# A change to a kernel

A Trainium2 kernel in raw Bass. Each change is traced through the code before it is run; then its result is given, and at the end why.

## The inputs

From the reference program:

~~~python
D_MODEL = 1024
BATCH = 1
SEQ = 256
DEPTH = 1
HEAD_DIM = 64
DIFF_WIDTH = D_MODEL // 2
DIFF_V_DIM = 2 * HEAD_DIM
N_DIFF_HEADS = DIFF_WIDTH // DIFF_V_DIM
MOBA_WIDTH = D_MODEL - DIFF_WIDTH
N_MOBA_HEADS = MOBA_WIDTH // HEAD_DIM
MIX_WIDTH = DIFF_WIDTH + MOBA_WIDTH
DQ_COLS = N_DIFF_HEADS * 2 * HEAD_DIM
DK_COLS = N_DIFF_HEADS * 2 * HEAD_DIM
DV_COLS = N_DIFF_HEADS * DIFF_V_DIM
MQ_COLS = N_MOBA_HEADS * HEAD_DIM
MK_COLS = N_MOBA_HEADS * HEAD_DIM
MV_COLS = N_MOBA_HEADS * HEAD_DIM
IN_WIDTH = DQ_COLS + DK_COLS + DV_COLS + MQ_COLS + MK_COLS + MV_COLS
Q_BLOCK = 128
MOBA_Q_BLOCK = 64
MOBA_BLOCK = 256
MOBA_TOPK = 3
N_BUCKETS = 32
MAX_DISTANCE = 128
N_BIAS_HEADS = N_DIFF_HEADS + N_MOBA_HEADS
N_GROUPS = 4
EXPERTS_PER_GROUP = 8
N_EXPERTS = N_GROUPS * EXPERTS_PER_GROUP
EXPERT_TOPK = 2
EXPERT_FF = D_MODEL // 2
EPS = 1e-6
NEG = -1e30
kernel_name = "hymba_diff_moba_hmoe_block"
_drawn_inputs = setup_inputs
def setup_inputs(seed: int = 0) -> dict:
    key = jax.random.key(seed)
    ks = jax.random.split(key, 24)
    f32 = jnp.float32
    nrm = lambda k, shape, s: jax.random.normal(k, shape, f32) * s
    gain = lambda k, shape: 1.0 + 0.05 * jax.random.normal(k, shape, f32)
    d = D_MODEL
    return {
        "x": nrm(ks[0], (BATCH, SEQ, d), 1.0),
        "c": nrm(ks[1], (BATCH, d), 1.0),
        "w_ada": nrm(ks[2], (DEPTH, d, 6 * d), 0.5 * d ** -0.5),
        "b_ada": nrm(ks[3], (DEPTH, 6 * d), 0.01),
        "pre_mix_gain": gain(ks[4], (DEPTH, d)),
        "post_mix_gain": gain(ks[5], (DEPTH, d)),
        "pre_ffn_gain": gain(ks[6], (DEPTH, d)),
        "post_ffn_gain": gain(ks[7], (DEPTH, d)),
        "w_in": nrm(ks[8], (DEPTH, d, IN_WIDTH), d ** -0.5),
        "lambda_q1": nrm(ks[9], (DEPTH, HEAD_DIM), 0.1),
        "lambda_k1": nrm(ks[10], (DEPTH, HEAD_DIM), 0.1),
        "lambda_q2": nrm(ks[11], (DEPTH, HEAD_DIM), 0.1),
        "lambda_k2": nrm(ks[12], (DEPTH, HEAD_DIM), 0.1),
        "diff_head_gain": gain(ks[13], (DEPTH, DIFF_V_DIM)),
        "w_out": nrm(ks[14], (DEPTH, MIX_WIDTH, d), MIX_WIDTH ** -0.5),
        "rel_bias": nrm(ks[15], (N_BUCKETS, N_BIAS_HEADS), 0.5),
        "w_group": nrm(ks[16], (DEPTH, d, N_GROUPS), d ** -0.5),
        "b_group": nrm(ks[17], (DEPTH, N_GROUPS), 0.01),
        "w_expert": nrm(ks[18], (DEPTH, d, N_EXPERTS), d ** -0.5),
        "b_expert": nrm(ks[19], (DEPTH, N_EXPERTS), 0.01),
        "w_gate": nrm(ks[20], (DEPTH, N_EXPERTS, d, EXPERT_FF), d ** -0.5),
        "w_up": nrm(ks[21], (DEPTH, N_EXPERTS, d, EXPERT_FF), d ** -0.5),
        "w_down": nrm(ks[22], (DEPTH, N_EXPERTS, EXPERT_FF, d), EXPERT_FF ** -0.5),
    }
def setup_inputs(seed=0):
    import zlib
    import numpy as np
    out = dict(_drawn_inputs(seed))
    spreads = {}
    factors = {'post_ffn_gain': 4.15,
     'lambda_q1': 8.0,
     'lambda_k1': 2.767,
     'b_group': 3.262,
     'b_expert': 2.959}
    for name, (base, spread) in spreads.items():
        noise = np.random.default_rng([zlib.crc32(name.encode()), seed]).standard_normal(out[name].shape)
        drawn = base * np.exp(spread * noise) if base else spread * noise
        out[name] = jnp.asarray(drawn.astype(out[name].dtype))
    for name, factor in factors.items():
        out[name] = (out[name] * factor).astype(out[name].dtype)
    return out
~~~

## The kernel

This version passes the check below. Parts that the changes do not touch are left out, as marked.

~~~python
import math
from contextlib import ExitStack
import concourse.bass as bass
from concourse import mybir
P = 128
SEQ, D = 256, 1024
TT = SEQ // P
DC = D // P
HEAD = 64
N_DIFF, N_MOBA = 4, 8
N_BIAS = N_DIFF + N_MOBA
PAIRS = N_DIFF + N_MOBA // 2
N_BUCKETS, MAX_DISTANCE = 32, 128
N_GROUPS, PER_GROUP = 4, 8
N_EXPERTS = N_GROUPS * PER_GROUP
FF = D // 2
FC = FF // P
EPS, NEG = 1e-6, -1e30
LAMBDA_INIT = 0.8 - 0.6 * math.exp(-0.3 * 0)
UW = 2048
# ... lines 21 to 23 left out
HALF = 512
UPE = 6
UPT = 2 * UPE
SLOTS = 64
PASSES = SEQ // SLOTS
TURNS = N_EXPERTS // 2
# ... lines 30 to 48 left out
UNIT_AT = {u: n for n, u in enumerate(UNITS)}
ADA_ORDER = [u for u in UNITS if u[0] == "ada"]
# ... lines 51 to 68 left out
def build(nc, x, c, w_ada, b_ada, pre_mix_gain, post_mix_gain, pre_ffn_gain, post_ffn_gain, w_in,
# ... lines 70 to 72 left out
    ALU, ACT, AX = mybir.AluOpType, mybir.ActivationFunctionType, mybir.AxisListType
    ctx = ExitStack()
    with ctx:
        def sb(name, shape, dt=f32, at=ctx):
            return at.enter_context(nc.sbuf_tensor(name, shape, dt))
        def sem(name):
            return ctx.enter_context(nc.semaphore(name))
        W = [sb(f"W{slot}", [P, UW]) for slot in range(RING)]
        X = sb("X", [P, TT, D])
        Hn = sb("Hn", [P, TT, D])
        G2 = sb("G2", [P, D])
        ident = sb("ident", [P, P])
        ones = sb("ones", [P, P])
        ident16 = sb("ident16", [P, P], bf16)
        slot_no = sb("slot_no", [P, SLOTS])
        num32 = sb("num32", [P, TT, N_EXPERTS])
        gcols = sb("gcols", [P, DC])
        scol = sb("scol", [P, DC])
        shcol = sb("shcol", [P, DC])
        cS = sb("cS", [P, DC])
# ... lines 93 to 99 stand in the diff
        posm = PG[:, :, 0, :].rearrange("p e t -> p t e")
        def gates(part):
            return PG[:, 0:N_EXPERTS, 1 + part, :].rearrange("p e t -> p t e")
        cur = sb("cur", [P, 2, 2, TT])
        cur16 = sb("cur16", [P, 2, 2, 3, TT], bf16)
# ... lines 105 to 112 stand in the diff
        toe = sb("toe", [P, N_BIAS, SEQ], at=early)
        S = sb("S", [P, 2, 2, 3 * P], at=early)
        PT = sb("PT", [P, 2, 3 * P], at=early)
        tabT = sb("tabT", [N_BIAS, N_BUCKETS], at=early)
# ... lines 117 to 122 stand in the diff
        cR, gainR = PT[0:DC, 1, 0:P], PT[0:DC, 1, P:2 * P]
        scaleR, shiftR = PT[0:DC, 1, 2 * P:3 * P], PT[0:DC, 0, 2 * P:3 * P]
# ... lines 125 to 143 stand in the diff
        ACC = PS[:, 4:8, :].rearrange("p (t n) f -> p t (n f)", t=TT)
        line_dram = nc.dram_tensor("line_dram", [N_BIAS, 3 * P], f32).ap()
        unit_in = [sem(f"unit_in{s}") for s in range(RING)]
        own_in = {v: sem(f"own_in{v}") for v in TWO_HOMES}
        ada_used, first_used, win_used = sem("ada_used"), sem("first_used"), sem("win_used")
# ... lines 149 to 154 left out
        c_in, ada_b_in, ada_b_rest, pre_gain_in, gain_in, tab_in, lam_in = (
            sem(n) for n in ("c_in", "ada_b_in", "ada_b_rest", "pre_gain_in", "gain_in", "tab_in", "lam_in"))
        router_in, hgain_in, line_out, toe_in = (sem(n) for n in ("router_in", "hgain_in", "line_out", "toe_in"))
        mod_zero, rest_zero, consts, table_set, pool_step = (sem(n) for n in ("mod_zero", "rest_zero", "consts", "table_set", "pool_step"))
        c_silu, mod_mm, mod_row = (sem(n) for n in ("c_silu", "mod_mm", "mod_row"))
        stat_sq, stat_std, stat_inv = sem("stat_sq"), sem("stat_std"), sem("stat_inv")
        h_ready, hT_mm, hT_ready = sem("h_ready"), sem("hT_mm"), sem("hT_ready")
        proj_ready, lam_sum, lam_exp, lam_ready = (sem(n) for n in ("proj_ready", "lam_sum", "lam_exp", "lam_ready"))
        score_mm, score_read, negmax, exp_ready, prob_ready = (sem(n) for n in ("score_mm", "score_read", "negmax", "exp_ready", "prob_ready"))
        pt_mm, pt_ready, pv_mm, y_ready = (sem(n) for n in ("pt_mm", "pt_ready", "pv_mm", "y_ready"))
        sq_mm, rms_ready, inv_rms, diag_ready, rms_mm, ydiff_ready = (
            sem(n) for n in ("sq_mm", "rms_ready", "inv_rms", "diag_ready", "rms_mm", "ydiff_ready"))
        out_mm, x2_ready, logit_mm, dve_step = (sem(n) for n in ("out_mm", "x2_ready", "logit_mm", "dve_step"))
        group_sub, group_exp, pair_sub, pair_exp = (sem(n) for n in ("group_sub", "group_exp", "pair_sub", "pair_exp"))
        gate_turned = sem("gate_turned")
        wout_used = sem("wout_used")
        out_half, y_sq, y_sum, h_half = sem("out_half"), sem("y_sq"), sem("y_sum"), sem("h_half")
        first_onehot, gates_ready, pg_filled = (sem(n) for n in ("first_onehot", "gates_ready", "pg_filled"))
        routed, pos_mm, placed = (sem(n) for n in ("routed", "pos_mm", "placed"))
        unit_used = [sem("even_used"), sem("odd_used")]
# ... lines 175 to 182 stand in the diff
        cur_ready, pass_shift, final_row, stored = sem("cur_ready"), sem("pass_shift"), sem("final_row"), sem("stored")
        final_scaled = sem("final_scaled")
        gained, warm = sem("gained"), sem("warm")
# ... lines 186 to 204 left out
        def more_passes(eng, most, one_pass, p=1):
# ... lines 206 to 247 left out
        def _(sp):
# ... lines 249 to 281 left out
            def fetch(v, odd, e, p=0):
                sp.dma_start(home(odd, v, p)[:], unit_source(e, v // 2)).then_inc(landing(odd, v, p), 16)
            def ready_at_first(v, odd):
                if not in_own(odd, v, 0):
                    wait_reader(BASE + v - RING)
                elif not odd:
# ... lines 288 to 298 stand in the diff
                user = turn - (2 if v in TWO_HOMES else 1)
                sp.wait_ge(unit_used[v % 2], UPE * user + v // 2 + 1)
# ... lines 301 to 329 left out
            for part in range(2 * TT):
                t, cols = part // 2, slice(part % 2 * 512, part % 2 * 512 + 512)
# ... lines 332 to 335 left out
        def _(pool):
            def on_all(row, n):
                return bass.AP(row.tensor, row.offset, [[0, P], [1, n]])
            nc.gpsimd.memset(ones[:], 1.0).then_inc(pool_step, 1)
            nc.gpsimd.memset(epsb[:], EPS).then_inc(consts, 1)
            pool.wait_ge(pool_step, 1)
            nc.gpsimd.affine_select(out=ident[:], in_=ones[:], compare_op=ALU.is_equal, fill=0.0, base=0,
# ... lines 343 to 349 stand in the diff
            nc.gpsimd.memset(S[:, 0, 0, 0:2 * P], 0.0).then_inc(bank_zero, 1)
            nc.gpsimd.memset(MOD[:, 2 * D:], 0.0).then_inc(rest_zero, 1)
            nc.gpsimd.memset(line[:], NEG).then_inc(pool_step, 1)
            pool.wait_ge(pool_step, 2)
            pool.wait_ge(tab_in, 16)
            spread = buckets()
# ... lines 356 to 358 left out
            pool.wait_ge(table_set, len(spread))
# ... lines 360 to 362 left out
            pool.dma_start(toe[:], bass.AP(line_dram.tensor, 0, [[1, P], [3 * P, N_BIAS], [1, SEQ]])).then_inc(toe_in, 16)
# ... lines 364 to 378 stand in the diff
            nc.gpsimd.memset(PG[:, :, 1:4, :], 0.0).then_inc(pg_filled, 1)
            pool.wait_ge(inv_rms, 1)
            n = N_DIFF * TT
# ... lines 382 to 394 stand in the diff
                pool.wait_ge(cur_ready, m)
# ... lines 396 to 404 left out
            def one_pass(p):
                at = TURNS * p
# ... lines 407 to 429 left out
        def _(act):
# ... lines 431 to 519 left out
            transposed(4)
# ... lines 521 to 557 stand in the diff
            def half_root(n, count):
                act.wait_ge(y_sum, count)
                nc.scalar.activation(st[:, n:n + 1], st[:, n:n + 1], ACT.Sqrt, bias=epsb[:], scale=1.0 / D).then_inc(stat_std, 1)
            act.wait_ge(out_mm, 1)
            root_mean(2, OUT[:, 0, :], sq)
            act.wait_ge(x2_ready, 1)
            root_mean(3, X[:, 0, :], sq)
# ... lines 565 to 591 stand in the diff
                    act.wait_ge(scat_mm, TURNS * p)
                def output_high(buf, units):
                    both_used(act, units)
                    nc.scalar.mul(YH[:], PS[:, 2:4, :].rearrange("p b f -> p (b f)"),
# ... lines 596 to 603 stand in the diff
                    both_used(act, n * UPE + 4)
                    nc.scalar.copy(GU[:, FF:2 * FF], PS[:, 1, :]).then_inc(gu_read, 1)
# ... lines 606 to 654 left out
        def _(dve):
            steps = [0]
            def link(ins):
                steps[0] += 1
                ins.then_inc(dve_step, 1)
                dve.wait_ge(dve_step, steps[0])
# ... lines 661 to 770 left out
            nc.vector.reciprocal(st[:, 56:64], st[:, 56:64]).then_inc(inv_rms, 1)
            def scale_diff(half):
                dve.wait_ge(rms_mm, half + 1)
                yd = qkT[:, 2 * half:2 * half + 2, :].rearrange("p h t -> p (h t)")
# ... lines 775 to 792 stand in the diff
                dve.wait_ge(y_sq, n - 3)
                dve.wait_ge(stat_sq, n + 1)
                a = 16 + 2 * (n - 4)
                nc.vector.tensor_tensor(st[:, n:n + 1], st[:, a:a + 1], st[:, a + 1:a + 2], ALU.add).then_inc(y_sum, 1)
            def scaled_out(half):
                dve.wait_ge(stat_sq if half else y_sq, 5 if half else 1)
                cols = row_half(half)
# ... lines 800 to 802 left out
            link(scaled_out(1))
            inverse(4)
            dve.wait_ge(stat_inv, 5)
            for half in range(2):
# ... lines 807 to 857 stand in the diff
            link(nc.vector.tensor_reduce(m2, R[7], AX.X, ALU.max))
            nc.vector.tensor_tensor(d, m2, m1, ALU.subtract).then_inc(pair_sub, 1)
            o2 = first_of(R[7], m2, 8, N_EXPERTS)
            nc.vector.tensor_tensor(m16[:], o1, o2, ALU.add).then_inc(routed, 1)
            dve.wait_ge(pg_filled, 1)
# ... lines 863 to 870 stand in the diff
            nc.vector.tensor_reduce(maxcnt[:], PS[0:1, 1, 64:64 + N_EXPERTS], AX.X, ALU.max).then_inc(placed, 1)
            def gate_parts():
                dve.wait_ge(group_exp, 1)
                link(nc.vector.tensor_reduce(gw, g4(0), AX.X, ALU.add))
# ... lines 875 to 890 left out
            def one_pass(p):
# ... lines 892 to 899 left out
                def last_output(half, done):
                    cols = slice(half * FF, (half + 1) * FF)
# ... lines 902 to 905 left out
                    nc.vector.scalar_tensor_tensor(YL[:, cols], PS[:, 2 + half, :], gcol[:, 1:2], YH[:, cols].bitcast(f32),
                                                   ALU.mult, ALU.subtract).then_inc(yl_ready if half else yl_half, 1)
                def tokens(n, begun):
# ... lines 909 to 915 stand in the diff
                    nc.vector.tensor_tensor(HT[:].rearrange("p k s -> p (k s)"), SG[:].rearrange("p k s -> p (k s)"),
                                            PS[:, 1, :], ALU.mult).then_inc(hid_ready, 1)
# ... lines 918 to 935 left out
            most = most_tokens(dve)
# ... lines 937 to 942 stand in the diff
            dve.wait_ge(final_scaled, 1)
            for t in range(TT):
                inverse(6 + t)
                dve.wait_ge(stat_inv, 7 + t)
                for half in range(2):
                    cols = slice(half * 512, half * 512 + 512)
                    nc.vector.scalar_tensor_tensor(Hn[:, t, cols], Hn[:, t, cols], st[:, 54 + t:55 + t], X[:, t, cols],
                                                   ALU.mult, ALU.add).then_inc(final_row, 1)
        @block.tensor
        def _(pe):
# ... lines 953 to 959 stand in the diff
                last.then_inc(mod_mm, 1)
            def mod_parts(a):
                return [MOD[:, a * D + 512 * b:a * D + 512 * b + 512] for b in range(2)]
# ... lines 963 to 967 left out
            def transpose_h(t, before_h, bank):
                pe.wait_ge(h_ready, before_h + t + 1)
                for half in range(2):
                    for k in range(4):
                        last = nc.tensor.transpose(PS[:, bank + 2 * t + half, k * P:(k + 1) * P],
                                                   Hn[:, t, (4 * half + k) * P:(4 * half + k + 1) * P], ident[:])
                    last.then_inc(hT_mm, 1)
# ... lines 975 to 1092 left out
            def weigh_values(g):
# ... lines 1094 to 1100 left out
                bank = value_bank(g)
                if g < N_DIFF:
                    jobs = [(0, slice(0, P), Hn[:, 0, g * P:(g + 1) * P], Hn[:, 1, g * P:(g + 1) * P])]
                else:
                    jobs = []
                    for m in range(2):
                        c0 = 512 + (2 * (g - N_DIFF) + m) * HEAD
                        jobs.append((m, slice(64 * m, 64 * m + 64), Hn[:, 0, c0:c0 + HEAD], Hn[:, 1, c0:c0 + HEAD]))
                for m, rows, v0, v1 in jobs:
# ... lines 1110 to 1122 stand in the diff
                else:
                    pe.wait_ge(ydiff_ready, half)
                nc.tensor.matmul(PS[:, 7, :], ones[:], diag[:, 4 * half:4 * half + 4, :].rearrange("p n q -> p (n q)"),
                                 start=True, stop=True).then_inc(rms_mm, 1)
# ... lines 1127 to 1160 left out
                return last
# ... lines 1162 to 1188 stand in the diff
            for half in range(2):
                for k in range(4):
                    arrived(("wout", k // 2, 0))
                    wo = W[slot_of(UNIT_AT["wout", k // 2, 0])][:, (k % 2) * D + half * 512:(k % 2) * D + half * 512 + 512]
                    last = nc.tensor.matmul(PS[:, 2 + half, :], qkT[:, output_chunk(k), P:2 * P], wo, start=False, stop=(k == 3))
                last.then_inc(out_mm if half else out_half, 1)
# ... lines 1195 to 1232 stand in the diff
                def gather(n, buf, turn):
# ... lines 1234 to 1281 left out
                def halves_of(which):
# ... lines 1283 to 1294 stand in the diff
                                prepare(n, odd, 3)
                        for which in (0, 1):
# ... lines 1297 to 1302 stand in the diff
                                                        home(odd, unit_of(u, which), p)[:, q * FF:(q + 1) * FF],
                                                        start=(k == 0), stop=(k == DC - 1))
# ... lines 1305 to 1348 left out
                def two(i):
                    for odd in (0, 1):
# ... lines 1351 to 1356 left out
                            prepare(n, odd)
# ... lines 1358 to 1365 stand in the diff
                                down(n - 1, i - 1, 1)
# ... lines 1367 to 1393 left out
~~~

## The check

Each version is built for the chip and then run in the instruction-level simulator with its race detector on. The run must end, and the outputs must be finite and agree with the reference within bounds. A version can fail by a data race, a semaphore race, a deadlock, NaN or inf, wrong values, a read of memory that it has not written, or a refusal by the build. The simulator fills memory that was never written with NaN and refuses most reads of bytes that still belong to an earlier tile. The race detector takes semaphore waits and drains, with what follows from them, as order. Queue order serves between TensorE's matmuls and transposes, except in the row-tile case below; on another engine it does not order a compute instruction's write after an earlier compute instruction's read, whatever the distance. It also counts as data races, when nothing orders them, two engines on one PSUM bank and 32-partition quadrant, reads included; two matmuls from different row tiles of one tiling mode into one bank and quadrant; and two Pool instructions in which different Q7 cores both read or both write the same 16 partitions, the cores being counted from each operand's start partition. A wait on an engine's compute instruction covers its earlier compute instructions. Most reads of SBUF or PSUM bytes last written under another tensor's name are refused, padding included.

## Change 1, to the kernel above

~~~diff
--- before.py
+++ after.py
@@ -93,7 +93,11 @@
         st = sb("st", [P, 64])
         epsb = sb("epsb", [P, 1])
         hgain = sb("hgain", [P, 1])
+        gain2 = sb("gain2", [P, DC])
+        scol2 = sb("scol2", [P, DC])
+        shcol2 = sb("shcol2", [P, DC])
         wr = sb("wr", [P, DC, N_GROUPS + N_EXPERTS])
+        bias = sb("bias", [P, N_GROUPS + N_EXPERTS])
         brow = sb("brow", [1, N_GROUPS + N_EXPERTS])
         LE = N_EXPERTS + 1
         PG = sb("PG", [P, LE, 4, TT])
@@ -105,8 +109,9 @@
         gate16 = sb("gate16", [P, TT, N_EXPERTS], bf16)
         maxcnt = sb("maxcnt", [1, 1], i32)
         rt = sb("rt", [P, 10, TT, N_EXPERTS])
+        wrs = rt[:].rearrange("p a t n -> p (a t n)")[:, 0:DC * (N_GROUPS + N_EXPERTS)].rearrange("p (k n) -> p k n", k=DC)
         logits = sb("logits", [P, TT, N_GROUPS + N_EXPERTS])
-        before16 = sb("before16", [P, P], bf16)
+        upto16 = sb("upto16", [P, P], bf16)
         ones16 = sb("ones16", [P, P], bf16)
         m16 = sb("m16", [P, TT, N_EXPERTS], bf16)
         early = ExitStack()
@@ -117,6 +122,7 @@
         line = sb("line", [N_BIAS, 3 * P], at=early)
         gain = sb("gain", [P, 3, D], at=early)
         before = gain[:, 0, 0:P]
+        upto = gain[:, 0, P:2 * P]
         qkT = sb("qkT", [P, 16, SEQ], at=early)
         MOD = sb("MOD", [P, 6 * D], at=early)
         hT = sb("hT", [P, DC, SEQ], at=early)
@@ -125,19 +131,21 @@
         lams = PT[:, 0, 0:4 * HEAD].rearrange("p (n d) -> p n d", n=4)
         early.close()
         sq = MOD[:, 0:D]
+        modR = MOD[:, 0:HALF]
         diag = MOD[:, D:2 * D].rearrange("p (n q) -> p n q", n=N_DIFF * TT)
         V = [sb(f"V{n}", [P, UW]) for n in range(len(EVEN_OWN) + 1)]
         H3 = sb("H3", [P, 3, TT, D], bf16)
         XT = sb("XT", [P, DC, 2 * SLOTS])
         SG = sb("SG", [P, FC, 2 * SLOTS])
+        V += [sb("V5", [P, UW]), Hn[:].rearrange("p t d -> p (t d)")]
         HT = sb("HT", [P, FC, 2 * SLOTS])
         ST = sb("ST", [P, 2, SEQ], f32r)
         OH = sb("OH", [P, 2, TT, 2 * SLOTS], bf16)
-        V += [sb("V5", [P, UW]), Hn[:].rearrange("p t d -> p (t d)")]
         GU = sb("GU", [P, 2 * FF])
         YH = sb("YH", [P, D], f32r)
         YL = sb("YL", [P, D], f32r)
         gcol = sb("gcol", [P, 2])
+        zeros = SG[:].rearrange("p k s -> p (k s)")[:, 0:256]
         junk = W[0][:, 0:D]
         PS = ctx.enter_context(nc.psum_tensor("PS", [P, 8, 512], f32))
         OUT = PS[:, 0:4, :].rearrange("p (t n) f -> p t (n f)", t=TT)
@@ -175,8 +183,12 @@
         onehot_ready, prep_mm, gather_mm, scatT_ready, xt_act, xt_dve = (
             sem(n) for n in ("onehot_ready", "prep_mm", "gather_mm", "scatT_ready", "xt_act", "xt_dve"))
         gu_read, gt_mm, silu_ready, hid_ready = (sem(n) for n in ("gu_read", "gt_mm", "silu_ready", "hid_ready"))
-        zero_ready, part_ready, rest_ready, h3_ready = (
-            sem(n) for n in ("zero_ready", "part_ready", "rest_ready", "h3_ready"))
+        zero_ready, high_ready, mid_ready, h3_ready = (
+            sem(n) for n in ("zero_ready", "high_ready", "mid_ready", "h3_ready"))
+        rest_ready = [sem(f"rest_ready{t}") for t in range(TT)]
+        mod_strips, strips_out, mod_turned, col2_ready, wrs_ready, bias_mm, bias_ready = (
+            sem(n) for n in ("mod_strips", "strips_out", "mod_turned", "col2_ready", "wrs_ready", "bias_mm", "bias_ready"))
+        hT_low, gain2_in, h0_ready = sem("hT_low"), sem("gain2_in"), sem("h0_ready")
         yh_ready, yl_ready, scat_mm = sem("yh_ready"), sem("yl_ready"), sem("scat_mm")
         gu_half, yh_half, yl_half = sem("gu_half"), sem("yh_half"), sem("yl_half")
         down_half = [sem("even_down_half"), sem("odd_down_half")]
@@ -288,11 +300,12 @@
                     sp.wait_ge(pt_mm, PAIRS)
                     if v > EVEN_OWN[1]:
                         sp.wait_ge(pv_mm, PAIRS)
-                        sp.wait_ge(gained, 2)
+                        sp.wait_ge(gained, 1)
                 elif v == ODD_OWN[0]:
-                    sp.wait_ge(gained, 2)
+                    sp.wait_ge(mod_turned, 1)
                 elif v == ODD_OWN[1]:
-                    sp.wait_ge(h_ready, 2 + TT)
+                    sp.wait_ge(x2_ready, 1 + TT)
+                    sp.wait_ge(mod_mm, 2)
                 else:
                     sp.wait_ge(h3_ready, TT)
             def load_unit(turn, v):
@@ -343,7 +356,9 @@
                                     pattern=[[-1, P]], channel_multiplier=1).then_inc(consts, 1)
             nc.gpsimd.affine_select(out=before, in_=ones[:], compare_op=ALU.is_gt, fill=0.0, base=0,
                                     pattern=[[1, P]], channel_multiplier=-1).then_inc(consts, 1)
-            nc.gpsimd.iota(slot_no[:], pattern=[[1, SLOTS]], base=0, channel_multiplier=0,
+            nc.gpsimd.affine_select(out=upto, in_=ones[:], compare_op=ALU.is_ge, fill=0.0, base=0,
+                                    pattern=[[1, P]], channel_multiplier=-1).then_inc(consts, 1)
+            nc.gpsimd.iota(slot_no[:], pattern=[[1, SLOTS]], base=1, channel_multiplier=0,
                            allow_small_or_imprecise_dtypes=True).then_inc(consts, 1)
             nc.gpsimd.iota(num32[:], pattern=[[0, TT], [1, N_EXPERTS]], base=-64, channel_multiplier=0,
                            allow_small_or_imprecise_dtypes=True).then_inc(consts, 1)
@@ -364,15 +379,18 @@
             pool.wait_ge(unit_in[slot_of(UNIT_AT["win", 5, 1])], 16 * uses_of(UNIT_AT["win", 5, 1]))
             with nc.allow_non_contiguous_dma(reason="router columns"):
                 pool.dma_start(gain[:, 1, :], on_all(post_mix_gain, D)).then_inc(gain_in, 16)
-                pool.dma_start(gain[:, 2, :], on_all(pre_ffn_gain, D)).then_inc(gain_in, 16)
+                pool.dma_start(gain2[:].rearrange("p (h q) -> p h q", h=2),
+                               pre_ffn_gain.rearrange("l (h p q) -> (l p) h q", p=P, h=2)).then_inc(gain2_in, 16)
                 pool.dma_start(G2[:], on_all(post_ffn_gain, D)).then_inc(gain_in, 16)
-                pool.dma_start(wr[:, :, 0:N_GROUPS], w_group[0].rearrange("(k p) n -> p k n", p=P)).then_inc(router_in, 16)
-                pool.dma_start(wr[:, :, N_GROUPS:], w_expert[0].rearrange("(k p) n -> p k n", p=P)).then_inc(router_in, 16)
+                for h in range(2):
+                    for w, cols in ((w_group, slice(0, N_GROUPS)), (w_expert, slice(N_GROUPS, None))):
+                        pool.dma_start(wr[:, 4 * h:4 * h + 4, cols],
+                                       w[0].rearrange("(h p q) n -> h p q n", p=P, h=2)[h]).then_inc(router_in, 16)
                 pool.dma_start(brow[:, 0:N_GROUPS], b_group).then_inc(router_in, 16)
                 pool.dma_start(brow[:, N_GROUPS:], b_expert).then_inc(router_in, 16)
             pool.wait_ge(consts, 2)
             nc.gpsimd.tensor_copy(ident16[:], ident[:]).then_inc(consts, 1)
-            nc.gpsimd.tensor_copy(before16[:], before).then_inc(consts, 1)
+            nc.gpsimd.tensor_copy(upto16[:], upto).then_inc(consts, 1)
             nc.gpsimd.tensor_copy(ones16[:], ones[:]).then_inc(consts, 1)
             nc.gpsimd.memset(PG[:], -1.0).then_inc(pool_step, 1)
             pool.wait_ge(pool_step, 3)
@@ -382,13 +400,21 @@
             nc.gpsimd.tensor_tensor(diag, ident[:].rearrange("p (o q) -> p o q", o=1).to_broadcast([P, n, P]),
                                     st[:, 56:56 + n].rearrange("p (n o) -> p n o", o=1).to_broadcast([P, n, P]),
                                     ALU.mult).then_inc(diag_ready, 1)
-            pool.wait_ge(gain_in, 48)
+            pool.wait_ge(gain_in, 32)
             pool.wait_ge(mod_row, 1)
             nc.gpsimd.tensor_tensor(MOD[:, 2 * D:3 * D], MOD[:, 2 * D:3 * D], gain[:, 1, :], ALU.mult).then_inc(gained, 1)
-            pool.wait_ge(mod_row, 3)
-            nc.gpsimd.tensor_tensor(MOD[:, 4 * D:5 * D], MOD[:, 4 * D:5 * D], gain[:, 2, :], ALU.mult).then_inc(gained, 1)
-            pool.wait_ge(mod_row, 4)
-            nc.gpsimd.tensor_tensor(G2[:], G2[:], MOD[:, 5 * D:], ALU.mult).then_inc(gained, 1)
+            pool.wait_ge(rms_mm, 2)
+            nc.gpsimd.memset(zeros, 0.0).then_inc(zero_ready, 1)
+            pool.wait_ge(stat_inv, 4)
+            nc.gpsimd.tensor_scalar(Hn[:, 0, :], X[:, 0, :], st[:, 51:52], None, ALU.mult).then_inc(h0_ready, 1)
+            pool.wait_ge(h0_ready, 1)
+            pool.wait_ge(high_ready, 1)
+            nc.gpsimd.tensor_tensor(Hn[:, 0, :], Hn[:, 0, :], H3[:, 0, 0, :], ALU.subtract).then_inc(rest_ready[0], 1)
+            for t in range(TT):
+                pool.wait_ge(mid_ready, t + 1)
+                nc.gpsimd.tensor_tensor(H3[:, 2, t, :], Hn[:, t, :], H3[:, 1, t, :], ALU.subtract).then_inc(h3_ready, 1)
+            pool.wait_ge(mod_row, 2)
+            nc.gpsimd.tensor_tensor(G2[:], G2[:], GU[:], ALU.mult).then_inc(gained, 1)
             def column(turn, buf):
                 nc.gpsimd.tensor_copy(cur[:, buf, :, :], PG[:, bass.ds(turn * 2, 2), 0, :]).then_inc(cur_ready, 1)
             def prepare(turn, buf, m, n):
@@ -521,37 +547,25 @@
             outputs(3)
             exps(6)
             projection(11)
-            def mod_row_copy(part):
-                act.wait_ge(mod_mm, part - 1)
-                into = MOD[:, part * D:(part + 1) * D]
-                if part == 4:
-                    nc.scalar.activation(into, PS[:, 0:2, :].rearrange("p b f -> p (b f)"), ACT.Identity,
-                                         bias=ones[:, 0:1]).then_inc(mod_row, 1)
-                else:
-                    nc.scalar.copy(into, PS[:, 0:2, :].rearrange("p b f -> p (b f)")).then_inc(mod_row, 1)
             transposed(5)
             outputs(4)
-            mod_row_copy(2)
+            act.wait_ge(mod_mm, 1)
+            nc.scalar.copy(MOD[:, 2 * D:3 * D], PS[:, 0:2, :].rearrange("p b f -> p (b f)")).then_inc(mod_row, 1)
             exps(7)
             transposed(6)
             outputs(5)
-            mod_row_copy(3)
             transposed(7)
+            act.wait_ge(mod_strips, 4)
+            nc.scalar.copy(modR, PS[:, 0, :]).then_inc(strips_out, 1)
             outputs(6)
             act.wait_ge(sq_mm, 1)
             nc.scalar.activation(st[:, 56:64], PS[:, 7, 0:N_DIFF * TT], ACT.Sqrt, bias=epsb[:],
                                  scale=1.0 / (2 * HEAD)).then_inc(rms_ready, 1)
-            mod_row_copy(4)
             outputs(7)
-            mod_row_copy(5)
-            def h2_transposed(t):
-                for g in (2 * t, 2 * t + 1):
-                    act.wait_ge(hT_mm, g + 1)
-                    nc.scalar.copy(hT[:, 4 * (g % 2):4 * (g % 2) + 4, t * P:(t + 1) * P],
-                                   PS[:, 4 + g, :].rearrange("p (k t) -> p k t", k=4)).then_inc(hT_ready, 1)
-            def first_part(t):
-                act.wait_ge(h_ready, 3 + t)
-                nc.scalar.copy(H3[:, 0, t, :], Hn[:, t, :]).then_inc(part_ready, 1)
+            def x2_transposed(g):
+                act.wait_ge(hT_mm, g + 1)
+                nc.scalar.copy(hT[:, 4 * (g % 2):4 * (g % 2) + 4, g // 2 * P:(g // 2 + 1) * P],
+                               PS[:, 4 + g, :].rearrange("p (k t) -> p k t", k=4)).then_inc(hT_ready, 1)
             def half_square(n, source, half):
                 cols = slice(half * FF, half * FF + FF)
                 nc.scalar.activation(sq[:, cols], source[:, cols], ACT.Square, accum_out=st[:, 16 + n:17 + n]).then_inc(stat_sq if half else y_sq, 1)
@@ -565,27 +579,33 @@
             act.wait_ge(out_half, 1)
             act.wait_ge(stat_sq, 4)
             half_square(0, OUT[:, 1, :], 0)
+            act.wait_ge(stat_inv, 4)
+            nc.scalar.mul(H3[:, 0, 0, :], X[:, 0, :], st[:, 51:52]).then_inc(high_ready, 1)
             act.wait_ge(out_mm, 2)
             half_square(1, OUT[:, 1, :], 1)
             half_root(4, 1)
-            h2_transposed(0)
+            x2_transposed(0)
+            x2_transposed(1)
+            act.wait_ge(bias_mm, 1)
+            nc.scalar.copy(bias[:], PS[:, 1, 0:36]).then_inc(bias_ready, 1)
             act.wait_ge(stat_sq, 5)
             act.wait_ge(x2_ready, 2)
             half_square(2, X[:, 1, :], 0)
             act.wait_ge(x2_ready, 3)
             half_square(3, X[:, 1, :], 1)
             half_root(5, 2)
-            first_part(0)
-            first_part(1)
-            h2_transposed(1)
-            for t in range(TT):
-                act.wait_ge(rest_ready, t + 1)
-                nc.scalar.copy(H3[:, 1, t, :], Hn[:, t, :]).then_inc(part_ready, 1)
+            x2_transposed(3)
+            act.wait_ge(rest_ready[0], 1)
+            nc.scalar.copy(H3[:, 1, 0, :], Hn[:, 0, :]).then_inc(mid_ready, 1)
+            act.wait_ge(rest_ready[1], 1)
+            nc.scalar.copy(H3[:, 1, 1, :], Hn[:, 1, :]).then_inc(mid_ready, 1)
             act.wait_ge(group_sub, 1)
             nc.scalar.activation(rt[:, 0, :, 0:N_GROUPS], rt[:, 0, :, 0:N_GROUPS], ACT.Exp).then_inc(group_exp, 1)
             act.wait_ge(pair_sub, 1)
             nc.scalar.activation(st[:, 44:46], st[:, 44:46], ACT.Exp).then_inc(pair_exp, 1)
             nc.scalar.activation(st[:, 15:16], epsb[:], ACT.Silu).then_inc(warm, 1)
+            act.wait_ge(mod_mm, 2)
+            nc.scalar.copy(GU[:], PS[:, 2:4, :].rearrange("p b f -> p (b f)")).then_inc(mod_row, 1)
             act.wait_ge(pos_mm, 1)
             def one_pass(p):
                 if p:
@@ -596,8 +616,11 @@
                                   gcol[:, buf:buf + 1]).then_inc(yh_ready, 1)
                 def tokens(n):
                     act.wait_ge(gather_mm, n * 2 + 1)
-                    nc.scalar.copy(XT[:, 0:4, :], PS[:, 2, :].rearrange("p (k s) -> p k s", k=4)).then_inc(xt_act, 1)
+                    for k in range(4):
+                        nc.scalar.activation(XT[:, k, :], PS[:, 2, k * P:(k + 1) * P], ACT.Identity,
+                                             bias=shcol2[:, k:k + 1], scale=scol2[:, k:k + 1]).then_inc(xt_act, 1)
                 def gate_half(n):
+                    act.wait_ge(gained, 2)
                     both_used(act, n * UPE + 2)
                     nc.scalar.copy(GU[:, 0:FF], PS[:, 0, :]).then_inc(gu_half, 1)
                 def up_half(n):
@@ -775,18 +798,23 @@
                 nc.vector.scalar_tensor_tensor(yd, yd, hgain[:], PS[:, 7, :], ALU.mult, ALU.mult).then_inc(ydiff_ready, 1)
             scale_diff(0)
             scale_diff(1)
-            dve.wait_ge(gained, 3)
+            dve.wait_ge(mod_turned, 1)
+            dve.wait_ge(gain2_in, 16)
+            turned = PS[:, 0, :].rearrange("p (q a h o) -> p a h q o", q=4, a=2, h=2)
+            nc.vector.tensor_copy(shcol2[:].rearrange("p (h q) -> p h q", h=2), turned[:, 0, :, :, 0]).then_inc(col2_ready, 1)
+            nc.vector.scalar_tensor_tensor(scol2[:].rearrange("p (h q) -> p h q", h=2), turned[:, 1, :, :, 0], 1.0,
+                                           gain2[:].rearrange("p (h q) -> p h q", h=2), ALU.add, ALU.mult).then_inc(col2_ready, 1)
+            dve.wait_ge(col2_ready, 2)
+            dve.wait_ge(router_in, 96)
+            nc.vector.tensor_tensor(wrs, wr[:], scol2[:].rearrange("p (k o) -> p k o", o=1).to_broadcast([P, DC, N_GROUPS + N_EXPERTS]),
+                                    ALU.mult).then_inc(wrs_ready, 1)
+            dve.wait_ge(gained, 1)
             dve.wait_ge(stat_sq, 3)
             link(nc.vector.tensor_tensor(Hn[:, 0, :], OUT[:, 0, :], MOD[:, 2 * D:3 * D], ALU.mult))
             inverse(2)
             dve.wait_ge(stat_inv, 3)
             nc.vector.scalar_tensor_tensor(X[:, 0, :], Hn[:, 0, :], st[:, 50:51], X[:, 0, :], ALU.mult, ALU.add).then_inc(x2_ready, 1)
-            dve.wait_ge(x2_ready, 1)
-            link(nc.vector.tensor_tensor(Hn[:, 0, :], X[:, 0, :], MOD[:, 4 * D:5 * D], ALU.mult))
             inverse(3)
-            dve.wait_ge(stat_inv, 4)
-            nc.vector.scalar_tensor_tensor(Hn[:, 0, :], Hn[:, 0, :], st[:, 51:52], MOD[:, 3 * D:4 * D],
-                                           ALU.mult, ALU.add).then_inc(h_ready, 1)
             def row_half(half):
                 return slice(half * FF, half * FF + FF)
             def row_sum(n):
@@ -807,51 +835,47 @@
                 cols = row_half(half)
                 nc.vector.scalar_tensor_tensor(X[:, 1, cols], Hn[:, 1, cols], st[:, 52:53], X[:, 1, cols],
                                                ALU.mult, ALU.add).then_inc(x2_ready, 1)
-            for half in range(2):
-                cols = row_half(half)
-                dve.wait_ge(x2_ready, 2 + half)
-                link(nc.vector.tensor_tensor(Hn[:, 1, cols], X[:, 1, cols], MOD[:, 4 * D + half * FF:4 * D + half * FF + FF], ALU.mult))
+            dve.wait_ge(hT_mm, 3)
+            nc.vector.tensor_copy(hT[:, 0:4, P:2 * P], PS[:, 6, :].rearrange("p (k t) -> p k t", k=4)).then_inc(hT_low, 1)
             row_sum(5)
             inverse(5)
             dve.wait_ge(stat_inv, 6)
-            for half in range(2):
-                cols = row_half(half)
-                nc.vector.scalar_tensor_tensor(Hn[:, 1, cols], Hn[:, 1, cols], st[:, 53:54], MOD[:, 3 * D + half * FF:3 * D + half * FF + FF],
-                                               ALU.mult, ALU.add).then_inc(h_ready if half else h_half, 1)
-            for t in range(TT):
-                dve.wait_ge(hT_mm, 2 * (t + 1))
-                dve.wait_ge(part_ready, t + 1)
-                nc.vector.tensor_tensor(Hn[:, t, :], Hn[:, t, :], H3[:, 0, t, :], ALU.subtract).then_inc(rest_ready, 1)
-            nc.vector.memset(GU[:, 0:256], 0.0).then_inc(zero_ready, 1)
-            def last_part(t):
-                dve.wait_ge(part_ready, TT + t + 1)
-                nc.vector.tensor_tensor(H3[:, 2, t, :], Hn[:, t, :], H3[:, 1, t, :], ALU.subtract).then_inc(h3_ready, 1)
-            last_part(0)
-            last_part(1)
+            nc.vector.tensor_scalar(H3[:, 0, 1, :], X[:, 1, :], st[:, 53:54], None, ALU.mult).then_inc(high_ready, 1)
+            dve.wait_ge(high_ready, 2)
+            nc.vector.scalar_tensor_tensor(Hn[:, 1, :], X[:, 1, :], st[:, 53:54], H3[:, 0, 1, :], ALU.mult, ALU.subtract).then_inc(rest_ready[1], 1)
             R = [rt[:, k, :, :] for k in range(10)]
             L = logits[:]
             G, E = L[:, :, 0:N_GROUPS], L[:, :, N_GROUPS:]
             g4 = lambda k: rt[:, k, :, 0:N_GROUPS]
             def spread(v, n):
                 return v.rearrange("p (t o) -> p t o", o=1).to_broadcast([P, TT, n])
+            def first_index(vals, most, k, n):
+                b = rt[:, k, :, 0:n]
+                for t in range(TT):
+                    last = nc.vector.scalar_tensor_tensor(b[:, t, :], vals[:, t, :], most[:, t:t + 1], num32[:, t, 0:n], ALU.is_equal, ALU.mult)
+                link(last)
+                link(nc.vector.tensor_reduce(st[:, 46:48], b, AX.X, ALU.min))
             def first_of(vals, most, k, n):
-                a, b = rt[:, k, :, 0:n], rt[:, k + 1, :, 0:n]
-                link(nc.vector.tensor_tensor(a, vals, spread(most, n), ALU.is_equal))
-                link(nc.vector.tensor_tensor(b, a, num32[:, :, 0:n], ALU.mult))
-                link(nc.vector.tensor_reduce(st[:, 46:48], b, AX.X, ALU.min))
+                first_index(vals, most, k, n)
+                a = rt[:, k + 1, :, 0:n]
                 link(nc.vector.tensor_tensor(a, num32[:, :, 0:n], spread(st[:, 46:48], n), ALU.is_equal))
                 return a
             dve.wait_ge(logit_mm, 1)
-            link(nc.vector.tensor_copy(L, PS[:, 0, 0:TT * 36].rearrange("p (t n) -> p t n", t=TT)))
+            dve.wait_ge(bias_ready, 1)
+            for t in range(TT):
+                last = nc.vector.scalar_tensor_tensor(L[:, t, :], PS[:, 0, t * 36:(t + 1) * 36], st[:, 51 + 2 * t:52 + 2 * t], bias[:],
+                                                      ALU.mult, ALU.add)
+            link(last)
             gm, gw, m1, m2, d, t1 = (st[:, a:a + 2] for a in (32, 34, 36, 38, 44, 40))
             link(nc.vector.tensor_reduce(gm, G, AX.X, ALU.max))
             nc.vector.tensor_tensor(g4(0), G, spread(gm, N_GROUPS), ALU.subtract).then_inc(group_sub, 1)
-            gsel = first_of(G, gm, 1, N_GROUPS)
-            link(nc.vector.tensor_scalar(g4(3), gsel, -1.0, -NEG, ALU.add, ALU.mult))
-            link(nc.vector.tensor_tensor(R[4].rearrange("p t (g j) -> p t g j", g=N_GROUPS),
-                                         E.rearrange("p t (g j) -> p t g j", g=N_GROUPS),
-                                         g4(3).rearrange("p t (g o) -> p t g o", o=1).to_broadcast([P, TT, N_GROUPS, PER_GROUP]),
-                                         ALU.add))
+            first_index(G, gm, 1, N_GROUPS)
+            link(nc.vector.tensor_tensor(g4(3), num32[:, :, 0:N_GROUPS], spread(st[:, 46:48], N_GROUPS), ALU.not_equal))
+            for t in range(TT):
+                last = nc.vector.scalar_tensor_tensor(R[4][:, t, :].rearrange("p (g j) -> p g j", g=N_GROUPS),
+                                                      g4(3)[:, t, :].rearrange("p (g o) -> p g o", o=1).to_broadcast([P, N_GROUPS, PER_GROUP]), NEG,
+                                                      E[:, t, :].rearrange("p (g j) -> p g j", g=N_GROUPS), ALU.mult, ALU.add)
+            link(last)
             link(nc.vector.tensor_reduce(m1, R[4], AX.X, ALU.max))
             o1 = first_of(R[4], m1, 5, N_EXPERTS)
             link(nc.vector.scalar_tensor_tensor(R[7], o1, 3.0 * NEG, R[4], ALU.mult, ALU.add))
@@ -863,8 +887,7 @@
             dve.wait_ge(routed, 1)
             dve.wait_ge(pos_mm, 1)
             place = PS[:, 1, 0:TT * N_EXPERTS].rearrange("p (t n) -> p t n", t=TT)
-            link(nc.vector.scalar_tensor_tensor(R[1], place, 1.0, m16[:], ALU.add, ALU.mult))
-            link(nc.vector.tensor_scalar(posm[:, :, 0:N_EXPERTS], R[1], -1.0, None, ALU.add))
+            link(nc.vector.tensor_tensor(posm[:, :, 0:N_EXPERTS], place, m16[:], ALU.mult))
             nc.vector.tensor_tensor(OH[:, 0, :, :].rearrange("p t (e s) -> p t e s", e=2),
                                     slot_no[:].rearrange("p (t e s) -> p t e s", t=1, e=1).to_broadcast([P, TT, 2, SLOTS]),
                                     spread_columns(PG[:, 0:2, 0, :]), ALU.is_equal).then_inc(first_onehot, 1)
@@ -909,7 +932,9 @@
                     if begun:
                         both_used(dve, n * UPE - 2)
                     dve.wait_ge(gather_mm, n * 2 + 2)
-                    nc.vector.tensor_copy(XT[:, 4:8, :], PS[:, 3, :].rearrange("p (k s) -> p k s", k=4)).then_inc(xt_dve, 1)
+                    for k in range(4, 8):
+                        nc.vector.tensor_scalar(XT[:, k, :], PS[:, 3, (k - 4) * P:(k - 3) * P], scol2[:, k:k + 1], shcol2[:, k:k + 1],
+                                                ALU.mult, ALU.add).then_inc(xt_dve, 1)
                 def hidden(n):
                     dve.wait_ge(silu_ready, n + 1)
                     dve.wait_ge(gt_mm, n + 1)
@@ -937,6 +962,7 @@
             one_pass(0)
             more_passes(dve, most, one_pass)
             dve.wait_ge(scat_mm, TURNS)
+            dve.wait_ge(gained, 2)
             nc.vector.tensor_tensor(Hn[:, 1, :], ACC[:, 1, :], G2[:], ALU.mult).then_inc(final_scaled, 1)
             dve.wait_ge(stat_sq, 7)
             link(nc.vector.tensor_tensor(Hn[:, 0, :], ACC[:, 0, :], G2[:], ALU.mult))
@@ -953,7 +979,7 @@
             def arrived(unit):
                 at = UNIT_AT[unit]
                 pe.wait_ge(unit_in[slot_of(at)], 16 * uses_of(at))
-            pe.wait_ge(consts, 5)
+            pe.wait_ge(consts, 6)
             def sum_rows(parts, first_bank):
                 for b, part in enumerate(parts):
                     last = nc.tensor.matmul(PS[:, first_bank + b, :], ones[:], part, start=True, stop=True)
@@ -1110,13 +1136,20 @@
                     nc.tensor.matmul(PS[rows, bank, 0:SEQ], v0, PT[:, m, 0:SEQ], start=True, stop=False)
                     last = nc.tensor.matmul(PS[rows, bank, P:SEQ], v1, PT[:, m, SEQ:3 * P], start=False, stop=True)
                 last.then_inc(pv_mm, 1)
-            def sum_part(a):
+            def sum_part(a, bank):
                 pe.wait_ge(ada_used, DC * (a // 2))
-                if a == 2:
-                    pe.wait_ge(proj_ready, 12)
-                else:
-                    pe.wait_ge(mod_row, a - 2)
-                sum_rows(mod_parts(a), 0)
+                sum_rows(mod_parts(a), bank)
+            def strips():
+                pe.wait_ge(ada_used, 2 * DC)
+                pe.wait_ge(mod_row, 1)
+                for n in range(4):
+                    nc.tensor.matmul(PS[32 * n:32 * n + 32, 0, :], ones[:, 0:32], MOD[:, 3 * D + n * HALF:3 * D + (n + 1) * HALF],
+                                     start=True, stop=True).then_inc(mod_strips, 1)
+            def turn_strips():
+                pe.wait_ge(strips_out, 1)
+                for q in range(4):
+                    last = nc.tensor.transpose(PS[:, 0, q * P:(q + 1) * P], modR[:, q:q + HALF - 3:4], ident[:])
+                last.then_inc(mod_turned, 1)
             def spread_inverse(half):
                 if half == 0:
                     pe.wait_ge(diag_ready, 1)
@@ -1162,27 +1195,27 @@
             def values_out(g):
                 pe.wait_ge(y_ready, N_DIFF + g + 1)
             weigh_values(4)
-            sum_part(2)
+            pe.wait_ge(proj_ready, 12)
+            sum_part(2, 0)
             weigh_values(5)
             transpose_probabilities(6)
             pe.wait_ge(score_read, 2 * PAIRS)
             values_out(4)
             project_out(1, [4], True, False)
-            sum_part(3)
             weigh_values(6)
             transpose_probabilities(7)
+            strips()
             values_out(5)
             project_out(1, [5], False, False)
-            sum_part(4)
             weigh_values(7)
+            turn_strips()
             values_out(6)
             project_out(1, [6], False, False)
-            sum_part(5)
             spread_inverse(0)
             values_out(7)
             project_out(1, [7], False, False)
             spread_inverse(1)
-            pe.wait_ge(mod_row, 4)
+            pe.wait_ge(col2_ready, 2)
             project_out(0, [4, 5, 6, 7], True, False).then_inc(wout_used, 1)
             pe.wait_ge(ydiff_ready, 2)
             project_out(0, [0, 1, 2, 3], False, True)
@@ -1195,38 +1228,49 @@
             def turn_over(n, bank):
                 for i in range(n):
                     nc.tensor.matmul(PS[:, bank, 0:P], ident[:], ident[:], start=True, stop=True)
-            pe.wait_ge(router_in, 64)
-            for t in range(TT):
-                if t:
-                    turn_over(4, 7)
-                    for half, ready, count in ((0, h_half, 1), (1, h_ready, 4)):
-                        pe.wait_ge(ready, count)
-                        for k in range(4):
-                            last = nc.tensor.transpose(PS[:, 6 + half, k * P:(k + 1) * P],
-                                                       Hn[:, 1, (4 * half + k) * P:(4 * half + k + 1) * P], ident[:])
-                        last.then_inc(hT_mm, 1)
-                else:
-                    transpose_h(0, 2, 4)
-                turn_over(1, 1 if t else 7)
-                pe.wait_ge(hT_ready, 2 * (t + 1))
+            def transpose_x2(g):
+                for k in range(4):
+                    at = g % 2 * FF + k
+                    last = nc.tensor.transpose(PS[:, 4 + g, k * P:(k + 1) * P], X[:, g // 2, at:at + FF - 3:4], ident[:])
+                last.then_inc(hT_mm, 1)
+            def logits_of(t):
                 lg = PS[:, 0, t * 36:(t + 1) * 36]
                 for k in range(DC):
-                    nc.tensor.matmul(lg, hT[:, k, t * P:(t + 1) * P], wr[:, k, :], start=(k == 0), stop=False)
-                last = nc.tensor.matmul(lg, ones[0:1, :], brow[0:1, :], start=False, stop=True)
-            last.then_inc(logit_mm, 1)
-            turn_over(9, 3)
-            pe.wait_ge(consts, 8)
+                    last = nc.tensor.matmul(lg, hT[:, k, t * P:(t + 1) * P], wrs[:, k, :], start=(k == 0), stop=(k == DC - 1))
+                return last
+            pe.wait_ge(x2_ready, 1)
+            transpose_x2(0)
+            transpose_x2(1)
+            pe.wait_ge(stat_sq, 3)
+            pe.wait_ge(router_in, 96)
+            for k in range(DC):
+                nc.tensor.matmul(PS[:, 1, 0:36], shcol2[:, k:k + 1].to_broadcast([P, P]), wr[:, k, :], start=(k == 0), stop=False)
+            nc.tensor.matmul(PS[:, 1, 0:36], ones[0:1, :], brow[0:1, :], start=False, stop=True).then_inc(bias_mm, 1)
+            for g in (2, 3):
+                pe.wait_ge(x2_ready, g)
+                transpose_x2(g)
+            pe.wait_ge(wrs_ready, 1)
+            pe.wait_ge(hT_ready, 2)
+            logits_of(0)
+            pe.wait_ge(hT_low, 1)
+            pe.wait_ge(hT_ready, 3)
+            logits_of(1).then_inc(logit_mm, 1)
+            pe.wait_ge(x2_ready, 3)
+            sum_part(5, 2)
+            pe.wait_ge(zero_ready, 1)
+            for b in range(4):
+                nc.tensor.matmul(PS[:, 4 + b, :], ident16[:], zeros.bitcast(bf16), start=True, stop=True)
+            turn_over(4, 1)
+            pe.wait_ge(consts, 9)
             pe.wait_ge(routed, 1)
             m0, m1 = m16[:, 0, :], m16[:, 1, :]
             E = N_EXPERTS
-            nc.tensor.matmul(PS[:, 1, 0:E], before16[:], m0, start=True, stop=True)
+            nc.tensor.matmul(PS[:, 1, 0:E], upto16[:], m0, start=True, stop=True)
             nc.tensor.matmul(PS[:, 1, E:2 * E], ones16[:], m0, start=True, stop=False)
-            nc.tensor.matmul(PS[:, 1, E:2 * E], before16[:], m1, start=False, stop=True)
+            nc.tensor.matmul(PS[:, 1, E:2 * E], upto16[:], m1, start=False, stop=True)
             nc.tensor.matmul(PS[:, 1, 2 * E:3 * E], ones16[:], m0, start=True, stop=False)
             nc.tensor.matmul(PS[:, 1, 2 * E:3 * E], ones16[:], m1, start=False, stop=True).then_inc(pos_mm, 1)
-            pe.wait_ge(zero_ready, 1)
-            for b in range(4):
-                nc.tensor.matmul(PS[:, 4 + b, :], ident16[:], GU[:, 0:256].bitcast(bf16), start=True, stop=True)
+            pe.wait_ge(mod_row, 2)
             turn_over(2, 3)
             pe.wait_ge(h3_ready, TT)
             def one_pass(p):
@@ -1283,12 +1327,9 @@
                     return slice(which * SLOTS, (which + 1) * SLOTS)
                 def gate_up(n, i, odd):
                     late = not (turn_in_pass(i, odd) or p)
-                    pe.wait_ge(xt_act, n + 1)
                     if not late:
                         pe.wait_ge(scatT_ready, n * 3 + 3)
                     for u in range(4):
-                        if u == 1:
-                            pe.wait_ge(xt_dve, n + 1)
                         if u == 3:
                             transpose_gate(n)
                             if late:
@@ -1297,6 +1338,10 @@
                             unit_arrived(pe, i, odd, unit_of(u, which), p)
                         for q in range(4):
                             k = 4 * (u % 2) + q
+                            if u < 2 and late:
+                                pe.wait_ge(xt_dve if u else xt_act, n * 4 + q + 1)
+                            elif u < 2 and q == 0:
+                                pe.wait_ge(xt_dve if u else xt_act, n * 4 + 4)
                             for which in (0, 1):
                                 rows = halves_of(which)
                                 last = nc.tensor.matmul(PS[rows, u // 2, :], XT[:, k, rows],
@@ -1358,8 +1403,8 @@
                         if turn == 2:
                             scatter(n - 2, odd)
                         if turn:
-                            pe.wait_ge(xt_act, n + 1)
-                            pe.wait_ge(xt_dve, n + 1)
+                            pe.wait_ge(xt_act, n * 4 + 4)
+                            pe.wait_ge(xt_dve, n * 4 + 4)
                             if odd:
                                 down(n - 1, i, 0)
                             else:
~~~

### Trace

1. Hunks in order.
- New tiles are `gain2`, `scol2`, `shcol2` and `bias`. `wrs` is a view of `rt`, `upto16` replaces `before16`, and `upto` lies in `gain[:,0,P:2P]`.
- `modR` aliases `sq`, `V5` moves ahead of `HT`, and `zeros` aliases `SG`.
- New semaphores are declared and the SP waits change.
- Pool: `upto`, `slot_no` base 1, router DMAs by (h p q), `zeros`, `h0_ready`, the rest and H3[2] work, and `G2*GU`.
- ACT: parts 3 to 5 are no longer copied one by one. It copies `modR`, H3[0,0], hT groups 0, 1 and 3, `bias`, H3[1] and GU, and writes XT with scale and bias.
- DVE: `scol2`, `shcol2`, `wrs`, hT group 2, H3[0,1], logits scaling, `first_index`, and `posm`.
- PE: `strips` and `turn_strips` (bank 0), `sum_part(5, 2)`, `transpose_x2`, bias matmuls (bank 1), zero matmuls, and XT waits.

2. Layout from the start of `early`, in bytes per partition. toe 0, S 12288, PT 18432, tabT 21504, line 21632, gain 23168, qkT 35456, MOD 51840, hT 76416 to 84608. The name `V5` suggests five earlier V tiles, which gives H3 40960, XT 53248, SG 57344, V5 59392, HT 67584, ST 69632, OH 71680, GU 72704, YH 76800. The list `EVEN_OWN` is left out. The new waits fit this layout: `zeros` falls on `diag` (55936 to 60032), and GU falls on part 5 and the head of hT.

3. Does the `zeros` memset overwrite a live `diag`? Pool first runs `pool.wait_ge(rms_mm, 2)`, the second and last read of `diag` by PE. Closed.

4. V5 (59392 to 67584) covers the tail of diag, part 2 and most of part 3. SP waits `x2_ready, 3`. DVE's last read of part 2 precedes that, and DVE had waited `mod_turned`, after the strips read part 3. Rms reads also precede it. V4 covers qkT chunks 0 to 5, and its wait `mod_turned` does not cover the output matmuls. The old `gained, 2` did not either, so any cover lies in `wait_reader` calls that are left out. What `gained, 2` did protect there, gain[2], is no longer written. V2 and V3 cover `upto` and gain[1], and `gained, 1` follows both Pool reads.

5. H3[0,0] (40960 to 43008) lies on qkT chunks 5.4 to 7.4. ACT writes it after `out_half` 1 but before `out_mm` 2, while PE still reads `qkT[:, output_chunk(k), P:2*P]`, k 0 to 3. `yd = qkT[:, 2 * half:2 * half + 2, :]` puts the diff outputs in chunks 0 to 3, ending at 39552. The body of `output_chunk` is left out; with those chunks there is no overlap. The other chunks are read by `project_out` calls issued before `out_half`.

6. Constants count: epsb, ident, before, upto, slot_no and num32 make 6, then three copies make 9, matching waits 6 and 9. The zero matmuls read `ident16` before `consts, 9`. Is that unordered? Pool issues the ident16 copy before the `zeros` memset, so `zero_ready, 1` covers it.

7. Bank 0. ACT reads part 2 from banks 0 and 1 (`mod_row` 1), and `strips` waits for it. Four matmuls write quadrants 0 to 3, each with its own start, so no zero region is shared. ACT waits `mod_strips, 4` and PE waits `strips_out`. Transpose q reads columns q, q+4, to q+508, 128 in all. Column q*128+32n of bank 0 holds entry 512n+4j+q of parts 3 and 4, so a=0 is shift and a=1 is scale, with k=4h+q. `wr` and `gain2` use the same (h p q) order. `project_out(0, ...)` waits `col2_ready, 2`, after DVE's read. No cycle appears: PE reaches `strips` before ACT needs it, and ACT copies `modR` before `outputs(6)`.

8. `modR` is overwritten by `sq` in `root_mean(2)` after `out_mm` 1, which PE issues after `turn_strips`. Ordered.

9. `wrs` takes 8*36=288 of 640 elements of `rt`. `router_in` is 6*16=96. DVE's first overwrite, `g4(0)`, comes after `logit_mm`. Bias in bank 1: PE waits `stat_sq, 3` and `x2_ready, 1`, covering both readers of OUT[:,0]. The stationary `shcol2[:, k:k+1].to_broadcast([P, P])` is a step-0 free dim with dim 0 intact, so every output row gets the same sum. `turn_over(4, 1)` rewrites bank 1 after `hT_ready, 3`, which ACT gives after its bias copy.

10. Logits: (X·wrs)·st + bias, with st 51 and 53 for t=0, 1, the inverses 3 and 5. This equals the old normalised product. The second group's start clears bits of bank 0, but the first group is complete.

11. `high_ready` is raised by ACT and by DVE. Can DVE's increment meet Pool's `high_ready, 1`? DVE waits `stat_inv, 6`, which follows ACT's `half_root(5, 2)`, issued after ACT's H3[0,0]. ACT's increment is therefore first. `rest_ready` is split per tile. `Hn[:, 1, :]` is rewritten by DVE after its own `high_ready, 2`, which covers its earlier reads. Pool's Hn[:,0] write waits `stat_inv, 4`, after DVE's x2 read.

12. Banks 4 to 7: transposes g=0, 1, 3 are read by ACT and g=2 by DVE. The zero matmuls follow `hT_ready, 3` and `hT_low, 1`. Banks 2 and 3: `sum_part(5, 2)` follows `x2_ready, 3`, which follows ACT's half squares through `half_root(4, 1)`. GU's write waits `mod_mm, 2`, after the reads of part 5 and of hT. `gained, 2` then holds `gate_half` until Pool has read GU. `gain_in` is 32 for two DMAs. PE waits `mod_row, 2` before bank 3 again.

13. Routing. `num32` runs from -64, so the minimum of equal*num is the first index. A group mismatch gives 1*NEG+E. The scratch planes 1, 3, 4, 5/6, 7 and 8/9 do not collide. `o1` moves from plane 5 to 6; uses by name hold, and the gate lines are left out. `upto` is j>=p, an inclusive count, matched by slot numbers 1 to 64. Unselected tokens get 0 and the pad expert -1, so neither matches; after a shift by 64 they stay out of range.

14. XT. An empty slot now becomes the shift rather than 0, but its gate and scatter rows are zero, so finite values drop out. Counts are 4 per turn: `n*4+q+1` for n=0 gives 1 to 4, and later turns wait `n*4+4`. The last turn of a pass has the same form. The gather lines are left out.

15. OH[:,0] (71680 to 72192) is in part 4, dead after `strips`. OH[:,1] reaches part 5, dead before `pos_mm`. New tiles add about 240 bytes.

16. No printed fault remains. The riskiest new access is ACT's H3[0,0] write beside PE's output matmuls, closed by the chunks in `yd = qkT[:, 2 * half:2 * half + 2, :]`. Next is V4's fetch, resting on unseen SP lines. The forecast is a pass.

Verdict before the run: it passes the check (chance of passing: 79 in 100).

### Result

The version passed the check.

## Why change 1 passed

A near version failed with a data race:

~~~text
RaceCondition: Single-core race (core 0)
WRITE(V3) without proper synchronization with prior op READ(gain) which is PE instruction #331, but this WRITE is only synchronized with PE instructions through #330. The current op is SDMA packets on HWDGE queue of SP (qSPDynamicHW) engines 0,1,2,3,4,5,6,7,8,9,10,11,12,13,14,15 (#59 on engine 0).
Prior Instruction I-3716 :  PE Matmult wait:S[strips_out]>=1 out=[dt.float32@PS_set:[[4096, 128], [1, 128]]] in=[dt.float32@ident_set:[[128, 128], [1, 128]], dt.float32@gain_set+2048:[[3072, 128], [4, 128]]] start_tensor_calc=True stop_tensor_calc=True is_transpose=True tile_size=(128, 128) tile_position=(0, 0) 
[cut]
~~~

From that version to this one:

~~~diff
--- before.py
+++ after.py
@@ -124,5 +124,4 @@
         before = gain[:, 0, 0:P]
         upto = gain[:, 0, P:2 * P]
-        modR = gain[:, 2, 0:HALF]
         qkT = sb("qkT", [P, 16, SEQ], at=early)
         MOD = sb("MOD", [P, 6 * D], at=early)
@@ -133,4 +132,5 @@
         early.close()
         sq = MOD[:, 0:D]
+        modR = MOD[:, 0:HALF]
         diag = MOD[:, D:2 * D].rearrange("p (n q) -> p n q", n=N_DIFF * TT)
         V = [sb(f"V{n}", [P, UW]) for n in range(len(EVEN_OWN) + 1)]
~~~

The easiest place to break was the scratch row `modR`, which ACT fills and `turn_strips` reads. Here it is `modR = MOD[:, 0:HALF]`, bytes 51840 to 53888. The tiles later laid there are the end of H3 and the head of XT, both written much later. Its first rewrite is as `sq`, after `act.wait_ge(out_mm, 1)`, and PE issues those matmuls after `turn_strips`.

The near version had `modR = gain[:, 2, 0:HALF]`, bytes 31360 to 33408. V3 covers 24576 to 32768. For V3 the printed SP waits are `pt_mm`, `pv_mm` at `PAIRS` and `gained, 1`. The last `pv_mm` comes from `weigh_values(7)`, and `turn_strips()` is issued right after it. None of the three covers the transposes.

The message matches: V3's write is ordered through PE #330, while #331 waits `strips_out` and reads `gain_set+2048`, which is `gain[:, 2, 0]`, the first transpose. The part of that old row inside V4 stood behind `mod_turned, 1`.

The deciding rule comes from the check and the message: a DMA write into reused bytes that were last read by another engine's compute instruction needs a wait that covers that read. With `gain[:, 2]` unused, `gained, 1` suffices for V3's share of `gain`.

On a chip. No chip run of this version is shown, and a pass in the simulator leaves that open.

The trace in hindsight. The forecast was right. Steps 4 and 8 decided it together. Step 4 shows that nothing writes gain[2] now and that `gained, 1` follows Pool's reads of `upto` and gain[1]. Step 8 orders the rewrite of `modR` through `out_mm`. The recounted addresses, the 6 and 9 for `consts`, 96 for `router_in`, 288 of 640 elements and 240 added bytes all hold.



Step 4 on V4 rests on left-out `wait_reader` calls and step 5 on the left-out body of `output_chunk`; the gather and gate lines were also unseen. The pass settles those doubts for the simulator only. Step 16 ranks the H3[0,0] write as riskiest, whereas the near run shows that the home of `modR` was the tighter spot.

To carry over. When a scratch row is placed in a reused region and a prefetch wait is weakened in the same change, list every later tile over those bytes and check that each fetch's waits cover the last reader of the row, including readers issued just after the counted instruction.
